# A change to a kernel

A Trainium2 kernel in raw Bass. Each change is traced through the code before it is run; then its result is given, and at the end why.

## The inputs

From the reference program:

~~~python
D_MODEL = 1024
BATCH = 1
SEQ = 256
DEPTH = 2
D_MIX = D_MODEL
HEAD_DIM = 64
M_WIDTH = D_MIX // 2
M_HEAD_DIM = 128
M_HEADS = M_WIDTH // M_HEAD_DIM
M_CHUNK = 64
CONV_W = 4
B_WIDTH = D_MIX // 4
B_HEADS = B_WIDTH // HEAD_DIM
MOBA_BLOCK = 256
MOBA_TOPK = 3
N_WIDTH = D_MIX // 4
N_HEADS = N_WIDTH // HEAD_DIM
CMP_LEN = 32
CMP_STRIDE = 16
CMP_HIDDEN = 128
SEL_BLOCK = 64
SEL_TOPK = 16
WINDOW = 512
Q_BLOCK = 64
D_FF = 4 * D_MODEL
ROPE_THETA = 500000.0
ROT_DIM = HEAD_DIM // 4
NORM_EPS = 1e-6
NEG = -1e30
BIG = 1e9
SPLITS = ((M_WIDTH,) * 4 + (M_HEADS, M_HEADS)
          + (B_WIDTH,) * 3
          + (N_WIDTH,) + (HEAD_DIM,) * 6
          + (3 * N_HEADS,))
D_IN = sum(SPLITS)
SPLIT_POINTS = tuple(int(v) for v in np.cumsum(SPLITS)[:-1])
GRID_W = 64
CTX_LEN = 256
N_MIXERS = 2
N_HEADS_2 = 8
N_KV_HEADS = 2
HEAD_DIM_2 = D_MODEL // N_HEADS_2
KV_REP = N_HEADS_2 // N_KV_HEADS
QKV_DIM = (N_HEADS_2 + 2 * N_KV_HEADS) * HEAD_DIM_2
Q_BLOCK_2 = 128
N_MOD = 6
def setup_inputs(seed=0):
    out = dict(first_inputs(seed))
    for name, value in second_inputs(seed + 1).items():
        if name != "x":
            out[name + "_2"] = value
    return out
def setup_inputs(seed=0):
    import zlib
    import numpy as np
    out = dict(_drawn_inputs(seed))
    spreads = {}
    factors = {'m_norm': 5.06,
     'moba_qk_norm': 8.0,
     'nsa_q_norm': 8.0,
     'nsa_k_norm': 8.0,
     'cmp_pe': 8.0,
     'norm_mix': 3.067,
     'ctx_2': 4.45,
     'norm1_gain_2': 8.0,
     'norm2_gain_2': 8.0,
     'q_norm_gain_2': 8.0,
     'k_norm_gain_2': 8.0,
     'attn_sinks_2': 8.0}
    for name, (base, spread) in spreads.items():
        noise = np.random.default_rng([zlib.crc32(name.encode()), seed]).standard_normal(out[name].shape)
        drawn = base * np.exp(spread * noise) if base else spread * noise
        out[name] = __import__('jax').numpy.asarray(drawn.astype(out[name].dtype))
    for name, factor in factors.items():
        out[name] = (out[name] * factor).astype(out[name].dtype)
    return out
~~~

## The kernel

This version passes the check below. Parts that the changes do not touch are left out, as marked.

~~~python
from collections import namedtuple
from contextlib import ExitStack
import numpy as np
import concourse.bass as bass
from concourse import mybir
P = 128
F32 = mybir.dt.float32
U32 = mybir.dt.uint32
ALU = mybir.AluOpType
ACT = mybir.ActivationFunctionType
AX = mybir.AxisListType.X
D = 1024
KT = D // P
S = 256
NT = S // P
DEPTH = 2
# ... lines 17 to 27 left out
N_MOD = 6
PH, TOPK, NK = 8, 16, 128
NE = NK * NK
GELU_C = 2.0 * float(np.sqrt(2.0 / np.pi))
CONST_COLS = {}
def constant_table():
# ... lines 34 to 47 left out
    half = HD2 // 2
# ... lines 49 to 65 left out
    for group in (parts, late):
        at = 0
# ... lines 68 to 81 left out
class Stage:
    def __init__(self, nc, sems, psum, order, after=None, pairs=4):
        self.nc, self.sems, self.n_sems, self.psum, self.pairs = nc, sems, after.n_sems if after else 0, psum, pairs
        self.at = {g: i for i, g in enumerate(order)}
        assert len(self.at) == len(order)
        self.mm = self.flag()
# ... lines 88 to 93 left out
    def pair(self, g):
        i = self.at[g] % self.pairs
        return self.psum[:, 2 * i:2 * i + 2, :]
    def computed(self, g):
        return self.mm, self.at[g] + 1
    def later(self, g):
        return self.at[g] >= self.pairs
    def freed(self, g):
        return self.out[self.at[g] % self.pairs], self.at[g] // self.pairs
    def empties(self, g):
        return self.out[self.at[g] % self.pairs], 1
    def emptied(self, g):
        return self.out[self.at[g] % self.pairs], self.at[g] // self.pairs + 1
# ... lines 107 to 116 left out
def flat(ap, pattern, **kw):
    return ap.rearrange(pattern, **kw)
# ... lines 119 to 124 left out
def flip(e, out, a, ident):
    return e.transpose(out, a, ident[0:a.shape[0], 0:a.shape[0]])
def matmuls(e, out, terms):
    last = None
# ... lines 129 to 135 stand in the diff
    ident, sel = C("ident"), C("sel").rearrange("p (h m) -> p h m", h=4)
    v = 1 if context else 0
    q_tiles = [2, 3] if context else [0, 1]
    h_tiles = [0, 1, 2, 3] if last else q_tiles
    kinds = [0, 1] if last else [v]
    heads = [(g, h) for g in q_tiles for h in range(H2)]
    n_heads = len(heads)
    order = ["cT"]
    order += [("mA", 0)] + [("mB", c) for c in range(4)] if context else []
    order += [("hT", g) for g in h_tiles]
    qkv = [(c, g) for c in (2, 0, 1) for g in (0, 2) if g in (q_tiles if c < 2 else h_tiles)]
# ... lines 147 to 150 left out
    g0, g1 = q_tiles
    tail = lambda g: [("oT", g), ("wo", g, 0), ("wo", g, 1), ("h2T", g)]
    among = {} if context else dict(zip((9, 10, 12, 16), tail(g0)))
    for i in range(n_heads + 2):
        order += [("s", i)] if i < n_heads else []
        order += [("p", i - 1)] if 0 <= i - 1 < n_heads else []
        order += [("o", i - 2)] if 0 <= i - 2 < n_heads else []
        order += [among[i]] if i in among else []
    order += [("mB", c) for c in range(4, 10)] if context else []
    if context:
        order += [("oT", g) for g in q_tiles]
# ... lines 162 to 168 stand in the diff
    st = Stage(nc, sems, psum, order, pairs=3 if part == "latents" else 4)
    par, late, dve, act_step, c_low, c_exp, c_ready, top_ready, head_exped, kv_saved, x_saved, kv_in, xc_in, xc_ready = st.flags(14)
    gains_in, mods_in, loaded, bias_in, spilled = (st.flags(n) for n in (2, 3, 6, 2, 2))
    m_used, m_added, n_ready, xc_loaded, x_loaded = st.flags(5)
    sumsq, var, rstd, h_ready, y_ready, mx_ready, exped, sink_exped, x_ready, kv_kept = st.flags(10)
    mod, H, hT, Y, QT, work, small = (sb[n] for n in ("mod", "H", "hT2", "Y", "QT2", "work", "small2"))
    crow, gains, qkg, sub, sink = sb["crow"], sb["gains"], sb["qkg"], sb["sub"], sb["sink"]
    h2T = flat(hT[:, :, :], "p k n -> p (k n)")[:, 0:KT * S].rearrange("p (k n) -> p k n", k=KT)
    brow, mrow = ([sb["rows"][:, 2 * a + j, :] for j in range(2)] for a in range(2)) if context else (None, None)
    of_chunk = lambda j: slice(32 * j, 32 * j + 2)
    pbuf = [tuple(work[:, 1536 * j + 512 * a:1536 * j + 512 * (a + 1)] for a in range(3)) for j in range(3)]
    qbuf = [work[:, 3072 + 512 * j:3584 + 512 * j] for j in range(3)]
# ... lines 181 to 185 left out
    nq, nh, n0 = len(q_tiles), len(h_tiles), h_tiles[0]
# ... lines 187 to 203 left out
    ada, wqkv, wo, wq = A["ada_w_2"][layer], A["w_qkv_2"][layer], A["w_o_2"][layer], A["peer_w_q_2"][layer]
# ... lines 205 to 226 left out
    ring = [r.rearrange("p (k n) -> p k n", k=KT) for r in sb["ring"]]
# ... lines 228 to 239 left out
    landed = lambda g: (loaded[slot_of[g][1]], 16 * (turn_of[g] + 1))
    def sync(e):
# ... lines 242 to 246 left out
        for src, g, where in plan:
# ... lines 248 to 251 left out
            e.dma_start(rows_in(g) if g[0] == "mL" else ring[where], src).then_inc(loaded[where], 16)
            if g[0] == "mL" and g[2] == 0:
# ... lines 254 to 256 left out
                e.dma_start(brow[m % 2], A["ada_rows"][layer + m // 3, m % 3]).then_inc(bias_in[m % 2], 16)
            if g == ("mL", 0, 3):
                e.dma_start(whole["x"], A["x"].rearrange("o (t p) d -> p (o t) d", p=P)).then_inc(x_loaded, 16)
            if g == ("mL", 3, 0):
                e.wait_ge(*st.emptied(("QT", 4)))
                e.dma_start(kept["kT"], sb["kTc"][:, :, :]).then_inc(kv_saved, 16)
                e.wait_ge(kv_kept, 1)
                e.dma_start(kept["vc"], sb["vc"][:, :, :]).then_inc(kv_saved, 16)
                e.wait_ge(x_ready, 2 * nq)
                for j in range(2):
                    e.dma_start(kept["xc"][:, j, :], xs[2 + j]).then_inc(x_saved, 16)
        if context:
# ... lines 269 to 271 left out
            e.dma_start(kept["SC"], sb["SC"][:, PH:2 * PH, :].rearrange("p f n -> p (f n)")).then_inc(kv_saved, 16)
            e.wait_ge(x_loaded, 16)
            e.wait_ge(kv_saved, 48)
# ... lines 275 to 281 stand in the diff
        e.dma_start(sub[:, 0:2, :], A["peer_sub_keys_2"][layer].rearrange("a k d -> k a d")).then_inc(par, 16)
        if context:
            e.dma_start(whole["xc"], A["ctx_2"].rearrange("o (t p) d -> p (o t) d", p=P)).then_inc(xc_loaded, 16)
        e.dma_start(gains[:, 0, :], A["norm1_gain_2"][layer:layer + 1, :].to_broadcast([P, D])).then_inc(gains_in[0], 16)
        if not context:
            if part == "latents":
                e.dma_start(sb["kTc"][:, :, :], kept["kT"]).then_inc(kv_in, 16)
                e.dma_start(sb["vc"][:, :, :], kept["vc"]).then_inc(kv_in, 16)
            if last:
                for t in range(NT):
                    e.dma_start(work[:, t * D:(t + 1) * D], kept["xc"][:, t, :]).then_inc(xc_in, 16)
                e.dma_start(work[:, 2 * D:3 * D], kept["mod0"][1:2, 5 * D:6 * D].to_broadcast([P, D])).then_inc(xc_in, 16)
            for k in kinds:
                for j in (1, 0):
                    e.dma_start(mod[:, mod_row(k, j), :], rows[k:k + 1, j, :].to_broadcast([P, D])).then_inc(mods_in[0], 16)
            e.dma_start(mod[:, 2, :], rows[0:1, 2, :].to_broadcast([P, D])).then_inc(mods_in[1], 16)
        e.dma_start(gains[:, 1, :], A["norm2_gain_2"][layer:layer + 1, :].to_broadcast([P, D])).then_inc(gains_in[1], 16)
        for j, name in enumerate(("q_norm_gain_2", "k_norm_gain_2")):
            e.dma_start(qkg[:, j, :], A[name][layer:layer + 1, :].to_broadcast([P, HD2])).then_inc(late, 16)
# ... lines 301 to 360 left out
        for i in range(n_heads + 1):
            if i < n_heads:
                sc, pr, pT = pbuf[i % 3]
                mx, den, ex = (stat[:, 4 * (i % 3) + a:4 * (i % 3) + a + 1] for a in range(3))
# ... lines 365 to 368 left out
                if last:
                    e.activation(pr, sc, ACT.Exp, bias=mx, accum_out=den).then_inc(exped, 1)
                    e.activation(ex, sink[:, h:h + 1], ACT.Exp, bias=mx).then_inc(sink_exped, 1)
                else:
                    e.activation(pr[:, 0:nk], st.pair(("s", i))[:, 0, 0:nk], ACT.Exp, bias=mx, accum_out=den).then_inc(*st.empties(("s", i)))
            if i > 0 and heads[i - 1][1] % 2:
# ... lines 375 to 377 left out
                e.activation(pbuf[(i - 1) % 3][2][:, 0:nk], st.pair(("p", i - 1))[:, 0, 0:nk], ACT.Copy).then_inc(*st.empties(("p", i - 1)))
# ... lines 379 to 382 left out
        if context:
            e.wait_ge(h_ready, 2)
            for c in (4, 5, 6, 7):
                shown(c)
        if context:
            for g in q_tiles:
                transposed(("oT", g))
            for j in range(nq):
                square_of(j)
            for g in q_tiles:
# ... lines 393 to 401 stand in the diff
        if not context:
            return
        for b in range(16):
# ... lines 405 to 407 left out
            e.activation(qbuf[b % 3][:, 0:S], st.pair(("q", b))[:, 0, 0:S], ACT.Copy).then_inc(*st.empties(("q", b)))
            if b in (7, 11, 15):
                spill(3 + (b - 7) // 4)
# ... lines 411 to 417 stand in the diff
                beside.vector(e, steps)
        n_marks = [0]
        def mark():
# ... lines 421 to 423 left out
        more(Beside.STEPS)
# ... lines 425 to 428 left out
        e.tensor_copy(sub[:, 2:4, :].rearrange("p a n -> p (a n)"), st.pair("cT")[:, 0, P:3 * P]).then_inc(*st.empties("cT"))
# ... lines 430 to 461 left out
        def normed(tiles, to, ss, rs_, n_squares, turn, after):
# ... lines 463 to 554 left out
            e.tensor_tensor(to, st.pair(("wo", g, c))[:, 0, :], mod[:, 2, c * 512:(c + 1) * 512], ALU.mult).then_inc(*st.empties(("wo", g, c)))
# ... lines 556 to 571 left out
        for i in range(n_heads + 2):
            if i < n_heads:
                sc, pr, pT = pbuf[i % 3]
                mx, den, ex = (stat[:, 4 * (i % 3) + a:4 * (i % 3) + a + 1] for a in range(3))
# ... lines 576 to 592 left out
            if 0 <= i - 1 < n_heads:
                j = i - 1
                den, ex = (stat[:, 4 * (j % 3) + a:4 * (j % 3) + a + 1] for a in (1, 2))
# ... lines 596 to 621 left out
        if context:
# ... lines 623 to 625 left out
            for c in range(2):
                for g in q_tiles:
                    projected(g, c)
            for j in range(2):
                variance(j)
            for c in range(6, 10):
                e.wait_ge(*st.emptied(("mB", c)))
            e.wait_ge(*own.now)
# ... lines 634 to 639 stand in the diff
            second_norm(1)
            e.wait_ge(mods_in[1], 32)
        if not context:
            return
        e.wait_ge(kv_kept, 1)
        SC, rt, chosen = sb["SC"], sb["rt"], sb["chosen"]
        for b in range(16):
            e.wait_ge(*st.computed(("sc", b)))
            e.tensor_copy(SC[:, :, :].rearrange("p (g h) n -> p g h n", h=PH)[:, :, b // 2, (b % 2) * P:(b % 2 + 1) * P],
# ... lines 649 to 651 left out
                e.wait_ge(n_ready, m - 2)
                biased(m, psum[:, 2 * (m - 3) + 1, :])
            if b % 2:
                e.wait_ge(*st.emptied(("sc", b - 1)))
# ... lines 656 to 672 stand in the diff
            flip(e, ps[:, 0, 8 * k:8 * k + 8], crow[:, k, :], ident)
        flip(e, ps[:, 0, P:2 * P], sub[:, 0, :], ident)
        flip(e, ps[:, 0, 2 * P:3 * P], sub[:, 1, :], ident).then_inc(st.mm, 1)
        def rows_of_weights(m, i, bank):
            g = ("mL", m, i)
            e.wait_ge(*landed(g))
# ... lines 679 to 684 left out
        def modulation(m):
            name = ("mA", m)
            if st.later(name):
                e.wait_ge(*st.freed(name))
            for i in range(4):
                done = rows_of_weights(m, i, st.pair(name)[:, 0, :])
            done.then_inc(st.mm, 1)
        def show(c):
# ... lines 693 to 696 left out
            at = of_chunk(c % 4)
# ... lines 698 to 770 left out
        for i in range(n_heads + 2):
# ... lines 772 to 777 left out
            if 0 <= i - 1 < n_heads:
                j = i - 1
                e.wait_ge(*st.freed(("p", j)))
                if last:
                    e.wait_ge(exped, j + 1)
# ... lines 783 to 786 left out
                done.then_inc(st.mm, 1)
            if i >= 2:
                j = i - 2
                e.wait_ge(*st.freed(("o", j)))
                e.wait_ge(*st.emptied(("p", j)))
                matmuls(e, st.pair(("o", j))[:, 0, 0:HD2], [(pbuf[j % 3][2][:, k * P:(k + 1) * P], val) for k, val in enumerate(values(heads[j][1]))]).then_inc(st.mm, 1)
            rows(1)
            if i in among:
                tail_group(among[i])
                if among[i][0] == "wo" and among[i][2] == 1:
                    mark(4)
        if context:
            for c in range(4, 10):
                show(c)
# ... lines 801 to 810 stand in the diff
            return
        for b in range(17):
            if b < 16:
                g = ("q", b)
                w = weights_of(wq_of(b))
                e.wait_ge(*landed(wq_of(b)))
                e.wait_ge(*st.freed(g))
                matmuls(e, st.pair(g)[:, 0, 0:S], [(w[:, k, wq_cols(b):wq_cols(b) + P], h2T[:, k, :]) for k in range(KT)]).then_inc(st.mm, 1)
            if b > 0:
                g = ("sc", b - 1)
                e.wait_ge(*st.freed(g))
                e.wait_ge(*st.emptied(("q", b - 1)))
                for j in range(2):
                    done = e.matmul(st.pair(g)[:, 0, j * P:(j + 1) * P], qbuf[(b - 1) % 3][:, j * P:(j + 1) * P], sub[:, 2 + (b - 1) % 2, :], start=True, stop=True)
                done.then_inc(st.mm, 1)
            if 1 <= b < 13:
                m, i = 3 + (b - 1) // 4, (b - 1) % 4
                done = rows_of_weights(m, i, psum[:, 2 * (m - 3) + 1, :])
                if i == 3:
# ... lines 830 to 836 stand in the diff
ROWS = 8
BATCH = 4
def routing_buffers(buf):
    rt, at = {}, 0
    for name, n in ROUTE:
        rt[name] = buf[:, at:at + n]
        at += n
    for name in ("v", "ix", "abu", "abf", "ixf", "pick", "idx", "g"):
        rt[name] = rt[name].rearrange("p (a k) -> p a k", k=TOPK)
    for name in ("dots", "w", "w1", "z1", "z2"):
        rt[name] = rt[name].rearrange("p (a k) -> p a k", k=ROWS)
    rt["eq"] = rt["eq"].rearrange("p (a k j) -> p a k j", a=2, j=TOPK)
    for name in ("ix", "tp", "abu", "idx"):
        rt[name] = rt[name].bitcast(U32)
# ... lines 851 to 861 left out
def route_half(e, own, rt, half, scores):
    top16(e, own, rt["v"][:, half, :], rt["ix"][:, half, :], scores, rt["cand2"][:, 0:NK])
def route_sums(e, own, rt, top_ready):
    cand = rt["cand"]
    sums = cand[:, :].rearrange("p (a b) -> p a b", a=TOPK)
    e.wait_ge(*own.now)
    e.tensor_tensor(sums, wide(rt["v"][:, 0, :], [P, TOPK, TOPK], 2), wide(rt["v"][:, 1, :], [P, TOPK, TOPK], 1), ALU.add).then_inc(*own.up())
    top16(e, own, rt["tv"], rt["tp"], cand, rt["cand2"])
    e.wait_ge(*own.now)
    e.tensor_scalar(rt["nm"], rt["tv"][:, 0:1], -1.0, None, ALU.mult).then_inc(top_ready, 1)
# ... lines 872 to 881 left out
    for half in range(2):
        e.tensor_tensor(eq[:, half], wide(abf[:, half, :], [P, TOPK, TOPK], 2), wide(C("iota"), [P, TOPK, TOPK], 1), ALU.is_equal).then_inc(*own.up())
    e.wait_ge(*own.now)
    for half in range(2):
# ... lines 886 to 889 left out
def route_context_head(e, own, rt, C, scores, chosen, q, top_ready, exped, n_exped):
    for half in range(2):
# ... lines 892 to 894 left out
    e.scalar_tensor_tensor(out=chosen["idx"][:, q, :], in0=rt["pick"][:, 0, :], scalar=float(NK), in1=rt["pick"][:, 1, :], op0=ALU.mult, op1=ALU.add).then_inc(*own.up())
    e.wait_ge(exped, n_exped)
    e.reciprocal(rt["z"], rt["z"]).then_inc(*own.up())
    e.wait_ge(*own.now)
    return e.tensor_scalar(chosen["g"][:, q, :], rt["ex"], rt["z"], None, ALU.mult).then_inc(*own.up())
def experts(nc, sems, psum, sb, A, C, xs, layer, front, beside=None):
    turns = [(g, f) for f in range(PH) for g in range(NT)]
    n_rows = len(turns) * TOPK
    slots = sb["slots"]
    ns = len(slots)
    st = Stage(nc, sems, psum, [("acc", g) for g in range(NT)], front.st)
    dve, top_ready, exped, idx_ready, dotted, squared, z_ready, tanh_ready, w_ready, diag_ready, added = st.flags(11)
    q_done, q_copied, sc_done, sc_copied = st.flags(4)
    row_in, wq_in = st.flags(ns), st.flags(2)
    rt, H, SC, mod, diag, qbuf, sub = sb["rt"], sb["H"], sb["SC"], sb["mod"], sb["diag"], sb["qbuf"], sb["sub"]
    hT = flat(sb["hT2"][:, :, :], "p k n -> p (k n)")[:, 0:KT * S].rearrange("p (k n) -> p k n", k=KT)
    table = A["peer_uv"].rearrange("l e d -> (l e) d")
# ... lines 912 to 917 stand in the diff
    ahead = lambda t: t + 4 if t + 4 < 2 * PH else None
    def sync(e):
        front.sync(e)
        front.slot_free(e)
        for f in range(PH):
            if f >= 2:
# ... lines 924 to 951 stand in the diff
            route_half(e, own, rt, half, SC[:, f % 3, g, half * NK:(half + 1) * NK])
        def picks(q):
            route_picks(e, own, rt, C, 1)
            if q >= 4:
                e.wait_ge(added, TOPK * (q - 3))
            pick = rt["pick"]
            e.scalar_tensor_tensor(out=rt["idx"][:, q % 4, :], in0=pick[:, 0, :], scalar=float(NK), in1=pick[:, 1, :], op0=ALU.mult, op1=ALU.add).then_inc(idx_ready, 1)
            e.wait_ge(exped, q + 1)
            e.reciprocal(rt["z"], rt["z"]).then_inc(*own.up())
            e.wait_ge(*own.now)
            e.tensor_scalar(rt["g"][:, q % 4, :], rt["ex"], rt["z"], 0.5, ALU.mult, ALU.mult).then_inc(*own.up())
        def dot(n):
            e.wait_ge(row_in[n % ns], 16 * (n // ns + 1))
            b = n // BATCH
            e.scalar_tensor_tensor(out=u_of(n), in0=u_of(n), scalar=1.0, in1=H[:, turns[n // TOPK][0], :], op0=ALU.mult, op1=ALU.mult,
                                   accum_out=rt["dots"][:, b % 2, n % BATCH:n % BATCH + 1]).then_inc(dotted, 1)
        def weights(b):
            d, z1, z2, w1, w = (rt[x][:, b % 2, 0:BATCH] for x in ("dots", "z1", "z2", "w1", "w"))
            k0 = b * BATCH % TOPK
            e.wait_ge(dotted, BATCH * (b + 1))
            e.tensor_tensor(w1, d, rt["g"][:, b * BATCH // TOPK % 4, k0:k0 + BATCH], ALU.mult).then_inc(*own.up())
            e.wait_ge(squared, b + 1)
            e.scalar_tensor_tensor(out=z1, in0=z1, scalar=GELU_C / 2, in1=d, op0=ALU.add, op1=ALU.mult).then_inc(z_ready, 1)
# ... lines 975 to 997 stand in the diff
                weights(b)
            if ahead(q):
                keep_scores(ahead(q))
        for g in range(NT):
            if g == 0:
                e.wait_ge(added, n_rows)
            e.wait_ge(*own.now)
            e.tensor_tensor(prod.rearrange("p (b n) -> p b n", b=2), st.pair(("acc", g))[:, :, :], mod[:, 2, :].rearrange("p (b n) -> p b n", b=2), ALU.mult).then_inc(*own.up())
# ... lines 1006 to 1017 stand in the diff
        def weights(b):
            d, z1, z2, w = (rt[x][:, b % 2, 0:BATCH] for x in ("dots", "z1", "z2", "w"))
            e.wait_ge(dotted, BATCH * (b + 1))
            e.activation(z1, d, ACT.Square, scale=float(np.sqrt(GELU_C / 2 * 0.044715))).then_inc(squared, 1)
            e.wait_ge(z_ready, b + 1)
            e.activation(z2, z1, ACT.Tanh).then_inc(tanh_ready, 1)
            e.wait_ge(w_ready, b + 1)
            if b >= 4:
# ... lines 1026 to 1059 stand in the diff
            for n in range(b * BATCH, (b + 1) * BATCH):
                g, f = turns[n // TOPK]
                k = n % TOPK
                e.wait_ge(diag_ready, n + 1)
                for half in range(2):
                    done = e.matmul(st.pair(("acc", g))[:, half, :], diag[:, n % (4 * BATCH), :], v_of(n)[:, half * 512:(half + 1) * 512],
                                    start=(f == 0 and k == 0), stop=(f == PH - 1 and k == TOPK - 1))
                done.then_inc(added, 1)
        queries(0)
        queries(1)
# ... lines 1070 to 1085 stand in the diff
            sums(4 * q + 3)
    st.run(sync, scalar, vector, gpsimd, tensor, beside and beside.sems[0])
class Beside:
    SLOTS, GROUPS, AHEAD = 8, 32, 8
    STEPS = NT * PH * TOPK
    EARLY = 144
    def __init__(self, sems, A, C, chosen, H, xc, slots, small, sums):
        self.C, self.chosen, self.H, self.xc, self.sems, self.slots, self.sums = C, chosen, H, xc, sems, slots, sums
        self.table = A["peer_uv"].rearrange("l e (two d) -> (l e two) d", two=2)
# ... lines 1095 to 1098 left out
        self.idx, self.g = ([per_tile(name, t) for t in range(NT)] for name in ("idx", "g"))
        self.columns = flat(xc[:, :, :], "p t n -> p (t n)").rearrange("p (j k c) -> p j k c", j=4, k=16)
        self.row_in = sems[0:8]
        (self.dotted, self.added, self.routed, self.step_sem, self.idx_cast, self.idx_flipped, self.idx_ready, self.z_ready, self.tanh_ready, self.w_ready,
         self.w_flipped, self.wT_ready, self.cleared, self.columns_set, self.summed) = sems[8:23]
        self.own = Tally(self.step_sem)
# ... lines 1105 to 1119 left out
    def placed(self):
        return self.at_vector, self.kept_weights, self.at_tensor
# ... lines 1122 to 1125 left out
    def vector(self, e, steps):
        for n in range(self.at_vector, min(self.at_vector + steps, self.STEPS)):
            t, s = divmod(n, PH * TOPK)
            row = self.landed_row(e, ("u", n))
            e.scalar_tensor_tensor(out=row, in0=row, scalar=1.0, in1=self.H[:, t, :], op0=ALU.mult, op1=ALU.mult, accum_out=self.dots[t][:, s:s + 1]).then_inc(self.dotted, 1)
        self.at_vector = min(self.at_vector + steps, self.STEPS)
# ... lines 1132 to 1140 left out
        own, d, g, z = self.own, self.dots[t], self.g[t], self.z
# ... lines 1142 to 1168 left out
    def tensor(self, e, groups):
        upto = min(self.at_tensor + groups, NT * self.GROUPS)
        for n in range(self.at_tensor, upto):
            t, i = divmod(n, self.GROUPS)
            if i % 16 == 0:
                e.wait_ge(self.columns_set, n // 16 + 1)
            rows = [self.landed_row(e, ("v", 4 * n + j)) for j in range(4)]
            for half in range(2):
                for j in range(4):
                    done = e.matmul(self.sums[32 * j:32 * j + 32, half, :], self.columns[:, j, i % 16, :], rows[j][:, half * 512:(half + 1) * 512], start=(i == 0), stop=(i == self.GROUPS - 1))
            done.then_inc(self.added, 1)
        self.at_tensor = upto
# ... lines 1181 to 1188 left out
    def set_columns(self, e, a):
        t, half = divmod(a, 2)
# ... lines 1191 to 1198 left out
        weights = self.g[t].rearrange("p (j i) -> p j i", j=4)[:, :, 16 * half:16 * half + 16]
        e.tensor_copy(diagonal(half), weights).then_inc(self.columns_set, 1)
    def gather(self, e, i):
        kind, n = self.rows[i]
        if i >= self.SLOTS:
            was, m = self.rows[i - self.SLOTS]
            e.wait_ge(*((self.dotted, m + 1) if was == "u" else (self.added, m // 4 + 1)))
        if kind == "u":
            t, s = divmod(n, PH * TOPK)
            if t and s % TOPK == 0:
                e.wait_ge(self.routed, s // TOPK + 1)
            at = self.idx[t][:, s:s + 1]
        else:
            t, r = divmod(n, 4 * self.GROUPS)
            if r == 0:
                e.wait_ge(self.idx_ready, t + 1)
            token = 32 * (r % 4) + r // 4
            at = self.turned_idx[t][:, token:token + 1]
        e.indirect_dma_start(out=self.slots[i % self.SLOTS], out_offset=None, in_=self.table, in_offset=bass.IndirectOffsetOnAxis(ap=at, axis=0),
                             element_offset=0 if kind == "u" else D).then_inc(self.row_in[i % self.SLOTS], 16)
    def gpsimd(self, e, done):
        dots, weights, groups = done
        over = next((i for i, (kind, n) in enumerate(self.rows) if n >= (dots if kind == "u" else 4 * groups)), len(self.rows))
        while self.at_gpsimd < len(self.actions):
            what, i = self.actions[self.at_gpsimd]
            if i >= over + self.AHEAD if what == "gather" else (i // 2 >= weights or 16 * i > groups):
                break
            (self.gather if what == "gather" else self.set_columns)(e, i)
            self.at_gpsimd += 1
    def landed(self, e):
        for j in range(self.SLOTS):
            e.wait_ge(self.row_in[j], 16 * len(range(j, len(self.rows), self.SLOTS)))
def first_order():
    order = [("hT", 0), ("hT", 1)] + [("qk", i) for i in range(4)] + ["gate", ("nat", 0), "o", "v", "M", "cn", ("nat", 1), "s0", "s1", ("nat", 2)]
# ... lines 1233 to 1240 left out
class Layer:
    def __init__(self, stage, l):
        self.stage, self.l, self.mm, self.flags = stage, l, stage.mm, stage.flags
    def pair(self, g):
        return self.stage.pair((self.l, g))
    def computed(self, g):
        return self.stage.computed((self.l, g))
    def later(self, g):
        return self.stage.later((self.l, g))
    def freed(self, g):
        return self.stage.freed((self.l, g))
    def empties(self, g):
        return self.stage.empties((self.l, g))
    def emptied(self, g):
        return self.stage.emptied((self.l, g))
# ... lines 1256 to 1264 left out
    def scalar(e):
        for b in blocks:
            b.scalar(e)
    def vector(e):
        for b in blocks:
            b.vector(e)
    def gpsimd(e):
        for b in blocks:
            b.gpsimd(e)
    def tensor(e):
        for b in blocks:
            b.tensor(e)
    stage.run(sync, scalar, vector, gpsimd, tensor)
def first_block(stage, loaded, blocks, sb, A, C, x, beside, l, key_scores):
# ... lines 1279 to 1281 left out
    st = Layer(stage, l)
# ... lines 1283 to 1286 left out
    ksq_ready, p_low, p_exp, pc_ready, mx_ready, exped, y_ready, squared, ff2_done, g_ready = st.flags(10)
    copied, pool_step = st.flags(2)
    last = l == DEPTH - 1
    accs = ("accA", "accB")
    top_ready, head_exped, scores_in = st.flags(3)
    later_scores = sb["sq"][:, 0:2 * PH * NK].rearrange("p (f n) -> p f n", f=PH)
    rt = routing_buffers(flat(sb["N"][:, :, :], "p t n -> p (t n)")[:, D:D + ROUTE_COLS])
    hn, arena, attn, sq, N = (sb[n] for n in ("hn", "arena", "attn", "sq", "N"))
    hT = arena[:, 0:2048].rearrange("p (k n) -> p k n", k=KT)
# ... lines 1296 to 1302 left out
    QT = arena[:, 0:3072].rearrange("p (s n) -> p s n", n=S)
# ... lines 1304 to 1315 left out
    half_of = lambda h: slice(64 * (h % 2), 64 * (h % 2) + 64)
    at_small = [0]
    def sm(n, n_rows=P):
# ... lines 1319 to 1357 left out
    landed = lambda name: (loaded[slot_of[name] % 3], 16 * (slot_of[name] // 3 + 1))
# ... lines 1359 to 1389 left out
    def scalar(e):
# ... lines 1391 to 1417 left out
        def natural_copy(c):
            at, n = ((0, 468), (468, 476), (944, 476))[c]
# ... lines 1420 to 1430 left out
        e.activation(rA, rA, ACT.Exp, scale=-1.0).then_inc(act_step, 1)
        e.wait_ge(act_step, 1)
        e.activation(rL, rA, ACT.Ln, bias=1.0).then_inc(l_ready, 1)
# ... lines 1434 to 1440 left out
        for h in range(MH):
            e.activation(W0[:, h, 0:P], W0[:, h, 0:P], ACT.Exp, bias=cc[:, 0, 0, h:h + 1]).then_inc(act_step, 1)
            Mb = flat(st.pair("M"), "p b (h n) -> p (b h) n", h=2)
            tail = e.activation(W0[:, h, P:S], Mb[:, h, P:S], ACT.Exp, bias=cc[:, 0, 0, h:h + 1], scale=-1.0)
# ... lines 1445 to 1456 left out
        def exps(i):
            f, t, nk, sc, pT, mx, den, tmp = unit(i)
            e.wait_ge(mx_ready, i + 1)
            for g in range(4):
                h = 2 * (g % 2) + g // 2
                e.activation(sc[:, g, :], sc[:, g, :], ACT.Exp, bias=mx[:, g:g + 1], accum_out=den[:, h:h + 1]).then_inc(exped, 1)
# ... lines 1463 to 1520 left out
        own = Tally(dve)
# ... lines 1522 to 1659 left out
        def scores(i):
            f, t, nk, sc, pT, mx, den, tmp = unit(i)
            e.wait_ge(*st.computed(("as", i)))
            if i == 2:
                e.wait_ge(*st.computed("cmp"))
                e.wait_ge(*st.computed(("mo", 1)))
            if i >= 3:
                e.wait_ge(*st.computed(("ao", i - 3)))
            s_of = flat(st.pair(("as", i)), "p b (h n) -> p (b h) n", h=2)[:, :, 0:nk]
            e.tensor_tensor(sc, s_of, wide(C("caus")[:, S - nk:S], [P, 4, nk], 1), ALU.add).then_inc(*st.empties(("as", i)))
            e.wait_ge(*st.emptied(("as", i)))
            e.tensor_reduce(mx, sc, AX, ALU.max, negate=True).then_inc(mx_ready, 1)
# ... lines 1672 to 1778 left out
            e.tensor_tensor(xv, xv, st.pair(("wo", c))[:, :, :], ALU.add).then_inc(*st.empties(("wo", c)))
# ... lines 1780 to 1820 left out
    def gpsimd(e):
        pairs = lambda g0, g1: (rs3[:, :, g0:g1], C("m05")[:, 0:NT * (g1 - g0)].rearrange("p (t g) -> p t g", t=NT))
        plain = lambda r, n: (r, C("m05")[0:r.shape[0], 0:n])
        beside.gpsimd(e, beside.marks[l, 0] if gone else (0, 0, 0))
        for t in range(NT):
            e.wait_ge(sumsq, t + 1)
            e.tensor_scalar(rs1[:, t:t + 1], ss1[:, t:t + 1], 1.0 / D, EPS, ALU.mult, ALU.add).then_inc(pool_step, 1)
            e.wait_ge(pool_step, t + 1)
            e.tensor_tensor(rs1[:, t:t + 1], rs1[:, t:t + 1], C("m05")[:, 0:1], ALU.pow).then_inc(rstd, 1)
        for turn, (r, power) in enumerate((pairs(0, 8), pairs(12, NG), plain(ssm, 8), plain(kss, 1), plain(rs2, NT))):
            beside.gpsimd(e, beside.marks[l, turn + 1])
            e.wait_ge(var, turn + 1)
            e.tensor_tensor(r, r, power, ALU.pow).then_inc(rstd, 1)
        if last:
            beside.gpsimd(e, beside.placed())
# ... lines 1836 to 1845 left out
    def tensor(e):
# ... lines 1847 to 1952 left out
        def scores(i):
            f, t, nk, sc, pT, mx, den, tmp = unit(i)
            q0, k0, _ = kinds[f]
            s_of = flat(claim(("as", i)), "p b (h n) -> p (b h) n", h=2)[:, :, 0:nk]
            for q in {0: (0, 1), 2: (2, 3)}.get(i, ()):
                e.wait_ge(*st.emptied(("QT", q)))
            for h in range(4):
                done = e.matmul(s_of[:, 2 * (h % 2) + h // 2, :], QT[half_of(h), q0 + h // 2, t * P:(t + 1) * P], QT[half_of(h), k0(h), 0:nk], start=True, stop=True)
            done.then_inc(st.mm, 1)
# ... lines 1962 to 1968 left out
        def out(i):
# ... lines 1970 to 1972 left out
            for h in range(4):
                at = (2 * (h % 2) + h // 2) * (t + 1)
# ... lines 1975 to 2036 left out
        for b in range(2):
            for t in range(NT):
                for j in range(2):
                    at = 4 * t + 2 * j + b
# ... lines 2041 to 2093 left out
def layer_memory(mem, persistent, part, spare=()):
    sb = dict(persistent)
    context, last = part == "context", part == "last"
# ... lines 2097 to 2100 left out
        sb[name] = mem(name, shape)
    big, ring, work, gains, aux, mod, H = (sb[name] for name in ("scores", "ring", "work", "gains", "aux", "mod", "H"))
    pair = lambda a, j: a[:, 2 * j:2 * j + 2, :].rearrange("p k n -> p (k n)")
# ... lines 2104 to 2107 left out
    sb["late"] = aux[:, 0:n_late]
    sb["kTc"] = aux[:, n_late:n_late + 512].rearrange("p (a n) -> p a n", a=KV2)
    sb["vc"] = aux[:, n_late + 512:n_late + 1024].rearrange("p (t n) -> p t n", t=2)
    if context:
        sb["SC"] = big[:, 0:4096].rearrange("p (f n) -> p f n", n=2 * NK)
        sb["rt"] = routing_buffers(big[:, 4096:4096 + ROUTE_COLS])
        sb["rows"] = mem("rows", [P, 4, 512])
        return sb
    sb["SC"] = big[:, 0:1536].rearrange("p (f g n) -> p f g n", f=3, g=NT)
# ... lines 2117 to 2128 stand in the diff
    sb = {}
    for name, shape in (("hn", [P, NT, D]), ("arena", [P, 8192]), ("N", [P, NT, NAT]), ("sq", [P, NT * NG * HD]),
                        ("attn", [P, 6144]), ("small", [P, 640]), ("pe_rows", [32, P]), ("g6", [P, 6, HD]),
                        ("cw2", [P, 2, HD]), ("cols", [P, KT, 8]), ("kv", [16, 4 * HD])):
        sb[name] = mem(name, shape)
    sb["ring"] = [mem(f"ring{i}", [P, 4096]) for i in range(3)]
    return sb
def build(nc, A, out):
    with ExitStack() as ctx:
        beside_sems = [ctx.enter_context(nc.semaphore(f"beside{i}")) for i in range(23)]
        sems = [ctx.enter_context(nc.semaphore(f"signal{i}")) for i in range(100)]
        psum = ctx.enter_context(nc.psum_tensor("psum", [P, 8, 512], F32))
# ... lines 2141 to 2143 left out
        C = lambda name: consts[:, CONST_COLS[name][0]:CONST_COLS[name][0] + CONST_COLS[name][1]]
# ... lines 2145 to 2147 left out
        dram = lambda name, shape: nc.dram_tensor(f"kept_{name}", shape, F32).ap()
        kept = {"mod0": dram("mod0", (2, N_MOD * D)), "mod1": dram("mod1", (2, N_MOD * D)), "kT": dram("kT", (P, KV2, S)), "vc": dram("vc", (P, 2, KV2 * HD2)),
                "xc": dram("xc", (P, NT, D)), "SC": dram("SC", (P, 2 * PH * NK))}
        with ExitStack() as both:
# ... lines 2152 to 2160 left out
            slots, small = held("slots", [P, 8, D]), held("small", [P, 5 * P])
# ... lines 2162 to 2164 left out
                first_blocks(nc, sems, psum, sb, A, C, x, beside, kept["SC"])
            with ExitStack() as whole:
                spare = [flat(slots[:, 2 * j:2 * j + 2, :], "p k n -> p (k n)") for j in range(4)] + [flat(beside_H[:, :, :], "p t n -> p (t n)")]
                sb = layer_memory(mem(whole, "latents_"), persistent, "latents", spare)
                front = attention(nc, sems, psum, sb, A, C, xs, kept, 0, "latents", beside)
                experts(nc, sems, psum, sb, A, C, xs, 0, front, beside)
        with ExitStack() as whole:
            sb = layer_memory(mem(whole, "last_"), persistent, "last", [flat(xc[:, :, :], "p t n -> p (t n)")])
            front = attention(nc, sems, psum, sb, A, C, xs, kept, 1, "last")
            experts(nc, sems, psum, sb, A, C, xs, 1, front)
        st = Stage(nc, sems, psum, [])
# ... lines 2176 to 2183 left out
def kernel(**inputs):
# ... lines 2185 to 2189 left out
    bias = np.zeros((DEPTH, 3, P, 512), np.float32)
# ... lines 2191 to 2196 left out
    A = {name: nc.dram_tensor(f"in_{name}", a.shape, F32, kind="ExternalInput").ap() for name, a in arrays.items()}
# ... lines 2198 to 2201 left out
~~~

## The check

Each version is built for the chip and then run in the instruction-level simulator with its race detector on. The run must end, and the outputs must be finite and agree with the reference within bounds. A version can fail by a data race, a semaphore race, a deadlock, NaN or inf, wrong values, a read of memory that it has not written, or a refusal by the build. The simulator fills memory that was never written with NaN and refuses most reads of bytes that still belong to an earlier tile.

## Change 1, to the kernel above

~~~diff
--- before.py
+++ after.py
@@ -129,7 +129,7 @@
     for i, (a, b) in enumerate(terms):
         last = e.matmul(out, a, b, start=(i == 0), stop=(i == len(terms) - 1))
     return last
-Front = namedtuple("Front", "st sync scalar vector gpsimd tensor slot_free")
+Front = namedtuple("Front", "st sync scalar vector gpsimd tensor slot_free ring_free normed")
 def attention(nc, sems, psum, sb, A, C, xs, kept, layer, part, beside=None, whole=None):
     context, last = part == "context", part == "last"
     L = lambda name: sb["late"][:, CONST_COLS[name][0]:CONST_COLS[name][0] + CONST_COLS[name][1]]
@@ -162,7 +162,7 @@
         order += [("wo", g, c) for c in range(2) for g in q_tiles]
         order += [("h2T", g) for g in q_tiles]
     else:
-        order += tail(g1)
+        order += ["qe", ("oT", g1), "se"] + tail(g1)[1:]
     for b in range(17) if context else ():
         order += [("q", b)] if b < 16 else []
         order += [("sc", b - 1)] if b > 0 else []
@@ -275,7 +275,7 @@
             e.wait_ge(x_saved, 32)
             e.nop()
     rows = kept[f"mod{layer}"].rearrange("v (j n) -> v j n", j=N_MOD)
-    def scalar(e):
+    def scalar(e, early=None):
         act = Tally(act_step)
         e.dma_start(crow[:, 0, :], A["c_2"].rearrange("o (k p) -> (o k) p", p=P)).then_inc(par, 16)
         e.dma_start(crow[:, 1, :], A["c_ctx_2"].rearrange("(k p) -> k p", p=P)).then_inc(par, 16)
@@ -393,9 +393,11 @@
                 transposed(("h2T", g))
         else:
             transposed(("h2T", g0))
+            early.keep_query(e, gains[:, 1, 0:2 * P])
             transposed(("oT", g1))
             if beside:
                 beside.all_summed(e)
+            early.exps(e)
             square_of(1)
             e.dma_start(mod[:, 2, :], rows[0:1, 5, :].to_broadcast([P, D])).then_inc(mods_in[1], 16)
             transposed(("h2T", g1))
@@ -411,7 +413,7 @@
             if b >= 3 and b % 2:
                 head_exps((b - 3) // 2)
         head_exps(PH - 1)
-    def vector(e):
+    def vector(e, early=None):
         own = Tally(dve)
         def more(steps):
             if beside:
@@ -634,6 +636,7 @@
             for j in range(2):
                 second_norm(j)
         else:
+            early.route(e)
             for c in range(2):
                 projected(g1, c)
             variance(1)
@@ -656,17 +659,19 @@
                 e.wait_ge(*st.emptied(("sc", b)))
                 f = b // 2
                 route_context_head(e, own, rt, C, SC[:, f, :], chosen, f, top_ready, head_exped, f + 1)
-    def gpsimd(e):
+    def gpsimd(e, early=None):
         for turn, (r, n) in enumerate(((rs1, nh), (rs[:, 32:40], 2 * nh), (rs[:, 0:8], 4 * nq), (rs[:, 8:16], 4 * nq), (rs2[:, 0:1], 1), (rs2[:, 1:2], 1))):
             if beside:
                 beside.gpsimd(e, beside.marks[part, turn])
+            if early and turn == 5:
+                if beside:
+                    beside.gpsimd(e, beside.placed())
+                    beside.landed(e)
+                    e.dma_reset()
+                early.gather(e)
             e.wait_ge(var, turn + 1)
             e.tensor_tensor(r[:, 0:n], r[:, 0:n], C("m05")[:, 0:n], ALU.pow).then_inc(rstd, 1)
-        if beside:
-            beside.gpsimd(e, beside.placed())
-            beside.landed(e)
-            e.dma_reset()
-    def tensor(e):
+    def tensor(e, early=None):
         e.wait_ge(par, 64 if context else 48)
         ps = st.pair("cT")
         for k in range(2):
@@ -801,10 +806,13 @@
             for group in [("oT", g) for g in q_tiles] + [("wo", g, c) for c in range(2) for g in q_tiles] + [("h2T", g) for g in q_tiles]:
                 tail_group(group)
         else:
+            early.queries(e)
             for group in tail(g1):
                 if group[0] == "h2T":
                     mark(5)
                 tail_group(group)
+                if group[0] == "oT":
+                    early.scores(e, gains[:, 1, 0:2 * P])
         for g in q_tiles:
             e.wait_ge(*st.emptied(("h2T", g)))
         if not context:
@@ -830,7 +838,7 @@
                     done.then_inc(n_ready, 1)
     if context:
         st.run(sync, scalar, vector, gpsimd, tensor)
-    return Front(st, sync, scalar, vector, gpsimd, tensor, lambda e: e.wait_ge(*st.computed(("qkv", 1, q_tiles[0]))))
+    return Front(st, sync, scalar, vector, gpsimd, tensor, lambda e: e.wait_ge(*st.computed(("qkv", 1, q_tiles[0]))), st.computed(("wo", g1, 1)), (h_ready, nh + nq))
 ROUTE = (("v", 32), ("ix", 32), ("cand", 256), ("cand2", 256), ("tv", 16), ("tp", 16), ("abu", 32), ("abf", 32), ("ixf", 32), ("eq", 512), ("pick", 32),
          ("nm", 1), ("z", 1), ("ex", 16), ("idx", 64), ("g", 64), ("dots", 16), ("w", 16), ("w1", 16), ("z1", 16), ("z2", 16))
 ROUTE_COLS = sum(n for _, n in ROUTE)
@@ -912,6 +920,8 @@
     wq = A["peer_w_q_2"][layer].rearrange("(k p) n -> p k n", p=P)
     wq_half = [sb["ring"][2][:, 2048 * j:2048 * (j + 1)].rearrange("p (k n) -> p k n", k=KT) for j in range(2)]
     bank_q, bank_sc = [psum[:, 4 + j, 0:S] for j in range(2)], [psum[:, 6 + j, 0:S] for j in range(2)]
+    first_tile = lambda b: 1 if b < 2 else 0
+    n_early = sb["n_early"]
     u_of = lambda n: slots[n % ns][:, 0:D]
     v_of = lambda n: slots[n % ns][:, D:2 * D]
     prod = u_of(0)
@@ -924,28 +934,65 @@
                 e.wait_ge(q_done, 2 * f - 2)
             e.dma_start(wq_half[f % 2], wq[:, :, f * S:(f + 1) * S]).then_inc(wq_in[f % 2], 16)
         e.nop()
+    def gather(e, n):
+        q, k = n // TOPK, n % TOPK
+        if k == 0:
+            e.wait_ge(idx_ready, q + 1)
+        if n == n_early:
+            e.wait_ge(*front.ring_free)
+        if n == ns - 2:
+            e.wait_ge(*front.normed)
+        if n >= ns:
+            e.wait_ge(added, n - ns + 1)
+        e.indirect_dma_start(out=slots[n % ns], out_offset=None, in_=table, in_offset=bass.IndirectOffsetOnAxis(ap=rt["idx"][:, q % 4, k:k + 1], axis=0),
+                             element_offset=layer * NE * 2 * D).then_inc(row_in[n % ns], 16)
+    class Early:
+        def queries(e):
+            e.wait_ge(wq_in[0], 16)
+            e.wait_ge(*front.st.emptied(("h2T", 0)))
+            e.wait_ge(*front.st.freed("qe"))
+            for b in range(2):
+                done = matmuls(e, front.st.pair("qe")[:, b, 0:P], [(wq_half[0][:, k, b * P:(b + 1) * P], hT[:, k, 0:P]) for k in range(KT)])
+            done.then_inc(front.st.mm, 1)
+        def keep_query(e, kept):
+            e.wait_ge(*front.st.computed("qe"))
+            e.activation(kept.rearrange("p (b n) -> p b n", b=2), front.st.pair("qe")[:, :, 0:P], ACT.Copy).then_inc(*front.st.empties("qe"))
+        def scores(e, kept):
+            e.wait_ge(*front.st.freed("se"))
+            e.wait_ge(*front.st.emptied("qe"))
+            for b in range(2):
+                done = e.matmul(front.st.pair("se")[:, 0, b * P:(b + 1) * P], kept[:, b * P:(b + 1) * P], sub[:, 2 + b, :], start=True, stop=True)
+            done.then_inc(front.st.mm, 1)
+        def exps(e):
+            e.wait_ge(top_ready, 1)
+            e.activation(rt["ex"], rt["tv"], ACT.Exp, bias=rt["nm"], accum_out=rt["z"]).then_inc(exped, 1)
+        def gather(e):
+            if beside:
+                e.wait_ge(beside.summed, 3)
+            for n in range(n_early):
+                gather(e, n)
     def gpsimd(e):
-        front.gpsimd(e)
-        if beside:
-            e.wait_ge(beside.summed, 3)
-        for n in range(n_rows):
-            q, k = n // TOPK, n % TOPK
-            if k == 0:
-                e.wait_ge(idx_ready, q + 1)
-            if n >= ns:
-                e.wait_ge(added, n - ns + 1)
-            e.indirect_dma_start(out=slots[n % ns], out_offset=None, in_=table, in_offset=bass.IndirectOffsetOnAxis(ap=rt["idx"][:, q % 4, k:k + 1], axis=0),
-                                 element_offset=layer * NE * 2 * D).then_inc(row_in[n % ns], 16)
+        front.gpsimd(e, Early)
+        for n in range(n_early, n_rows):
+            gather(e, n)
         for j in range(ns):
             e.wait_ge(row_in[j], 16 * len(range(j, n_rows, ns)))
         e.dma_reset()
     def vector(e):
-        front.vector(e)
         own = Tally(dve)
+        def route_first(e):
+            e.wait_ge(*front.st.computed("se"))
+            e.tensor_copy(SC[:, 0, 0, :], front.st.pair("se")[:, 0, 0:S]).then_inc(*front.st.empties("se"))
+            e.wait_ge(*front.st.emptied("se"))
+            for half in range(2):
+                route_half(e, own, rt, half, SC[:, 0, 0, half * NK:(half + 1) * NK])
+            route_sums(e, own, rt, top_ready)
+            picks(0)
         def keep_scores(b):
             e.wait_ge(*own.now)
             e.wait_ge(sc_done, b + 1)
-            e.tensor_copy(SC[:, b // 2 % 3, :, (b % 2) * P:(b % 2 + 1) * P], bank_sc[b % 2].rearrange("p (g n) -> p g n", n=P)).then_inc(sc_copied, 1)
+            g = first_tile(b)
+            e.tensor_copy(SC[:, b // 2 % 3, g:, (b % 2) * P:(b % 2 + 1) * P], bank_sc[b % 2].rearrange("p (g n) -> p g n", n=P)[:, g:, :]).then_inc(sc_copied, 1)
         def half_of(q, half):
             g, f = turns[q]
             e.wait_ge(sc_copied, 2 * f + 2)
@@ -975,23 +1022,34 @@
             e.wait_ge(*own.now)
             e.wait_ge(tanh_ready, b + 1)
             e.scalar_tensor_tensor(out=w, in0=z2, scalar=1.0, in1=w1, op0=ALU.add, op1=ALU.mult).then_inc(w_ready, 1)
+        Early.route = route_first
+        front.vector(e, Early)
+        for b in range(2):
+            for r in range(BATCH):
+                dot(b * BATCH + r)
+            weights(b)
         keep_scores(0)
         keep_scores(1)
-        for q in (0, 1):
-            half_of(q, 0)
-            half_of(q, 1)
-            route_sums(e, own, rt, top_ready)
-            picks(q)
-            keep_scores(2 + q)
+        half_of(1, 0)
+        half_of(1, 1)
+        route_sums(e, own, rt, top_ready)
+        picks(1)
+        keep_scores(2)
+        keep_scores(3)
         for q in range(len(turns)):
             more = q + 2 < len(turns)
-            for j in range(TOPK // BATCH):
+            for j in range(2 if q == 0 else 0, TOPK // BATCH):
                 b = TOPK // BATCH * q + j
                 for r in range(BATCH):
                     dot(b * BATCH + r)
-                if more and j < 2:
+                if q == 0 and j == 2:
+                    half_of(2, 0)
+                    half_of(2, 1)
+                if q == 0 and j == 3:
+                    route_sums(e, own, rt, top_ready)
+                if q > 0 and more and j < 2:
                     half_of(q + 2, j)
-                if more and j == 2:
+                if q > 0 and more and j == 2:
                     route_sums(e, own, rt, top_ready)
                 if more and j == 3:
                     picks(q + 2)
@@ -1006,12 +1064,13 @@
             e.wait_ge(*own.now)
             e.tensor_tensor(xs[g], xs[g], prod, ALU.add).then_inc(*own.up())
     def scalar(e):
-        front.scalar(e)
+        front.scalar(e, Early)
         def keep_queries(b):
             e.wait_ge(q_done, b + 1)
             if b >= 2:
                 e.wait_ge(sc_done, b - 1)
-            e.activation(qbuf[b % 2], bank_q[b % 2], ACT.Copy).then_inc(q_copied, 1)
+            at = first_tile(b) * P
+            e.activation(qbuf[b % 2][:, at:], bank_q[b % 2][:, at:], ACT.Copy).then_inc(q_copied, 1)
         def route(q):
             e.wait_ge(top_ready, q + 1)
             e.activation(rt["ex"], rt["tv"], ACT.Exp, bias=rt["nm"], accum_out=rt["z"]).then_inc(exped, 1)
@@ -1026,34 +1085,37 @@
                 e.wait_ge(added, BATCH * (b - 3))
             for r in range(BATCH):
                 e.activation(diag[:, (b % 4) * BATCH + r, :], C("ident"), ACT.Copy, scale=w[:, r:r + 1]).then_inc(diag_ready, 1)
+        weights(0)
         keep_queries(0)
         keep_queries(1)
+        weights(1)
         keep_queries(2)
-        route(0)
         keep_queries(3)
         route(1)
         for q in range(len(turns)):
-            weights(4 * q)
+            if q > 0:
+                weights(4 * q)
             if ahead(q):
                 keep_queries(ahead(q))
-            weights(4 * q + 1)
+            if q > 0:
+                weights(4 * q + 1)
             weights(4 * q + 2)
             if q + 2 < len(turns):
                 route(q + 2)
             weights(4 * q + 3)
     def tensor(e):
-        front.tensor(e)
+        front.tensor(e, Early)
         def queries(b):
-            f = b // 2
+            f, at = b // 2, first_tile(b) * P
             e.wait_ge(wq_in[f % 2], 16 * (f // 2 + 1))
             if b >= 2:
                 e.wait_ge(q_copied, b - 1)
-            matmuls(e, bank_q[b % 2], [(wq_half[f % 2][:, k, (b % 2) * P:(b % 2 + 1) * P], hT[:, k, :]) for k in range(KT)]).then_inc(q_done, 1)
+            matmuls(e, bank_q[b % 2][:, at:], [(wq_half[f % 2][:, k, (b % 2) * P:(b % 2 + 1) * P], hT[:, k, at:]) for k in range(KT)]).then_inc(q_done, 1)
         def scores(b):
             e.wait_ge(q_copied, b + 1)
             if b >= 2:
                 e.wait_ge(sc_copied, b - 1)
-            for j in range(2):
+            for j in range(first_tile(b), 2):
                 done = e.matmul(bank_sc[b % 2][:, j * P:(j + 1) * P], qbuf[b % 2][:, j * P:(j + 1) * P], sub[:, 2 + b % 2, :], start=True, stop=True)
             done.then_inc(sc_done, 1)
         def sums(b):
@@ -1070,16 +1132,19 @@
         if beside:
             e.wait_ge(beside.summed, 3)
         scores(0)
+        scores(1)
+        sums(0)
         queries(2)
-        scores(1)
         queries(3)
+        sums(1)
         scores(2)
         scores(3)
         for q in range(len(turns)):
             if ahead(q):
                 queries(ahead(q))
-            sums(4 * q)
-            sums(4 * q + 1)
+            if q > 0:
+                sums(4 * q)
+                sums(4 * q + 1)
             if ahead(q):
                 scores(ahead(q))
             sums(4 * q + 2)
@@ -2117,12 +2182,16 @@
     sb["rt"] = routing_buffers(big[:, 1536:1536 + ROUTE_COLS])
     sb["diag"] = big[:, 1536 + ROUTE_COLS:3584 + ROUTE_COLS].rearrange("p (k n) -> p k n", n=P)
     sb["qbuf"] = [work[:, 4096 + S * j:4096 + S * (j + 1)] for j in range(2)]
-    slots = [ring[:, j // 2, 2048 * (j % 2):2048 * (j % 2 + 1)] for j in range(4)] + [work[:, 0:2048], work[:, 2048:4096]]
-    slots += [pair(gains, 0), aux[:, 0:2048], pair(mod, 0), *spare]
+    slots = [*spare]
     if last:
         at = 3584 + ROUTE_COLS
-        slots += [mod[:, 3:5, :].rearrange("p k n -> p (k n)"), pair(H, 1), flat(sb["hT2"][:, :, :], "p k n -> p (k n)")[:, 2048:4096]]
+        slots += [mod[:, 3:5, :].rearrange("p k n -> p (k n)"), pair(H, 1)]
         slots += [big[:, at + 2048 * j:at + 2048 * (j + 1)] for j in range(2)]
+    slots += [work[:, 0:2048], work[:, 2048:4096], aux[:, 0:2048]]
+    sb["n_early"] = len(slots)
+    slots += [ring[:, j // 2, 2048 * (j % 2):2048 * (j % 2 + 1)] for j in range(4)]
+    slots += [flat(sb["hT2"][:, :, :], "p k n -> p (k n)")[:, 2048:4096]] if last else []
+    slots += [pair(gains, 0), pair(mod, 0)]
     sb["slots"] = slots
     return sb
 def first_memory(mem):
~~~

### Trace

1. The diff hunk by hunk.
- `Front` gains `ring_free` and `normed`.
- `order` gains `"qe"` and `"se"` (PSUM pairs, `st.mm` counts).
- Front `scalar` gains `keep_query` (writes `gains[:, 1, 0:256]`) and `exps`. Front `vector` gains `early.route` (SC, rt in `big`).
- Front `gpsimd` moves the beside drain ahead of turn 5 and adds 8 gathers. Front `tensor` adds `queries` and `scores`.
- `experts` gets `first_tile`, `n_early`, `gather` and class `Early`. Vector, scalar and tensor prologues are reordered for q = 0.
- `slots` is reordered.

2. Slot list. Latents: `spare` has 4 + 1 = 5 entries, then work, work, aux, giving `n_early` = 8. Ring gives 12, then gains and mod give ns = 14. Last: xc, mod 3:5, H pair, two of big = 5, plus 3 = 8; ring 12, hT2 tail 13, gains and mod 15. The old counts were also 14 and 15, so `st.flags(ns)` takes the same semaphores. `n == ns - 2` is 12 and 13, the gains slot in each case. `n == 8` is the first ring slot. The gates land on the right entries.

3. Names. `Early.gather` calls `gather(e, n)`; a class body is no enclosing scope for its methods, so this is the three-line-gated function in `experts`. `route_first` uses `picks`, defined before `front.vector(e, Early)` runs. The context part calls its functions with `early=None`, and each `early.` use is in a non-context branch or behind `if early`. Context `order` holds `("wo", g1, 1)`, so the new `Front` expression builds.

4. Does the PE issue order match `order`? The loop ends i=16: p15, o14, h2T g0; i=17: o15. Then the code issues qe, oT g1, se, wo 0, wo 1, h2T g1, exactly `["qe", ("oT", g1), "se"] + tail(g1)[1:]`. Each increments `st.mm` once. With three pairs, qe follows o14, oT g1 follows h2T g0, se follows o15, wo 0 follows qe, wo 1 follows oT g1, h2T g1 follows se. Each predecessor gets one `empties`: qe by `keep_query`, se by the vector copy.

5. Can the new front cycle stall? Tensor qe waits for h2T g0 emptied, done by scalar just before `keep_query`. Tensor oT g1 needs only H from the vector loop. Tensor se waits for qe emptied. Vector then copies se, routes, raises `top_ready` to 1 and waits for exped 1 in `picks(0)`. Scalar reaches `early.exps` after oT g1 and `all_summed`. That call could stall if it needed vector work from `projected(g1)`; its body is left out. In the printed vector tail only `projected`, `variance`, `second_norm` and the `mods_in[1]` wait follow the route. Tensor wo 0 and wo 1 need no vector projection to be issued, so beside groups placed up to `mark(5)` remain reachable. No cycle is printed.

6. GpSimd drain before turn 5. The gathers issued up to `placed()` each need the row eight places earlier consumed, and `landed` needs all beside rows arrived. Formerly scalar passed `all_summed` before `square_of(1)`, which feeds variance(1), var = 6; hence beside was already required to end before turn 5's pow. Gather 0 waits `summed` 3 and idx_ready 1, raised before vector's exped wait. Then var 6 follows from vector. The moved block retains its waits.

7. Do early gathers destroy live front data? Slots work 0:4096 held `pbuf`. idx_ready 1 follows se computed; PE starts and completes matmuls in program order per the Trainium skill's TensorE page, so every P·V read is done. Could `projected(g1)` use work as scratch? Its `to` is left out, but `projected(g0)` was placed among heads 9 to 16 while all three pbufs cycled over 0:4608. Scratch there would already collide. Aux holds late tables, kTc and vc, attention inputs consumed by o15 at the latest so far as printed. Mod 3:5 and the H pair in last belong to context tiles.

8. `gains[:, 1, 0:256]` as the kept query: is the norm2 gain still needed by `second_norm(1)`? The norm body is left out. Folding gain into a mod row before tile 0 would make it dead; qe waits h2T g0, hence after second_norm(0). Nothing printed shows a later read. The kept query is read by se, before `normed`, before the gather into gains. SC and rt occupy `big`; whether `big` still holds something for wo is unseen too.

9. Expert prologue. Vector: dots 0–3, weights(0), dots 4–7, weights(1). Rows 0–7 come before the ring gate. Scalar: weights(0), keep_queries 0, 1 (q_done 1, 2), weights(1), keep_queries 2 (q_done 3, sc_done 1), 3. Tensor: queries 0, 1, scores 0, 1, sums(0), queries 2, 3, sums(1), scores 2, 3. sums(0) needs diag 1–4 from weights(0); queries 2 needs q_copied 1; scores 2 needs sc_copied 1 from keep_scores(0) after weights(1). Vector picks(1) needs exped 2 from route(1), after keep_queries(3), q_done 4. All are reachable.

10. weights(0) reads `rt["g"]` written by `picks(0)` with `own.up()`, without `own.now` first. Is it ordered? `e.wait_ge(dotted, 4)` waits on four later Vector instructions. The Vector queue is strict FIFO, and the skill's VectorE page reports that one intervening op or a semaphore removes the stale read. The dotted wait closes it.

11. Tile slices. For b < 2, `at` = 128: matmul, copy and scores use columns 128:256, and keep_scores copies g = 1 only, leaving SC[0, 0] from the early route. half_of(1) waits sc_copied 2. The f=2 weight load waits q_done 2, after PE has passed qe. Middle, q = 0: half_of(2) needs sc_copied 4, met by keep_scores(3); exped 3 comes from route(2) after weights(2). ex is overwritten only after top_ready 2, behind `own.now`. Last: the 256 rows are waited for slot by slot, and acc start stays at `f == 0 and k == 0`.

12. PSUM. Experts' banks 4–7 are first written after h2T g1 is emptied; se and wo were emptied earlier by the vector chain leading to it. Banks 6 and 7 wait for `summed` 3 in latents.

13. Weighing. No fault is established. The riskiest new access is the scalar write into `gains[:, 1, 0:256]`, held behind `e.wait_ge(*front.st.emptied(("h2T", 0)))`, next to the early writes into `big` and work, held behind se. Hidden norm and layout lines leave some doubt; the forecast is a pass.

Verdict before the run: it passes the check (chance of passing: 73 in 100).

### Result

The version passed the check. It also gave the right result on a Trainium2 chip.

## Why change 1 passed

A near version failed with a data race:

~~~text
RaceCondition: Single-core race (core 0)
WRITE(sb_last_hT2) without proper synchronization with prior op READ(sb_last_hT2) which is PE instruction #4137, but this WRITE is only synchronized with PE instructions through #4124. The current op is SDMA packets on SWDGE queue 0 (qPoolDynamic) engines 0,1,2,3,4,5,6,7,8,9,10,11,12,13,14,15 (#771 on engine 0).
Prior Instruction I-18256 :  PE Matmult out=[dt.float32@psum_set+2048:[[4096, 128], [1, 512]]] in=[dt.float32@sb_last_ring_set+6144:[[12288, 128], [1, 512]], dt.float32@sb_last_hT2_set+2176:[[4096, 128], [1, 128]]] start_tensor_calc=False stop_tensor_calc=False tile_size=(128, 128) tile_position=(0, 0) 
[cut]
~~~

From that version to this one:

~~~diff
--- before.py
+++ after.py
@@ -922,5 +922,5 @@
     bank_q, bank_sc = [psum[:, 4 + j, 0:S] for j in range(2)], [psum[:, 6 + j, 0:S] for j in range(2)]
     first_tile = lambda b: 1 if b < 2 else 0
-    n_early = 8
+    n_early = sb["n_early"]
     u_of = lambda n: slots[n % ns][:, 0:D]
     v_of = lambda n: slots[n % ns][:, D:2 * D]
@@ -939,5 +939,5 @@
         if k == 0:
             e.wait_ge(idx_ready, q + 1)
-        if n == ns - 6:
+        if n == n_early:
             e.wait_ge(*front.ring_free)
         if n == ns - 2:
@@ -2186,8 +2186,11 @@
     if last:
         at = 3584 + ROUTE_COLS
-        slots += [mod[:, 3:5, :].rearrange("p k n -> p (k n)"), pair(H, 1), flat(sb["hT2"][:, :, :], "p k n -> p (k n)")[:, 2048:4096]]
+        slots += [mod[:, 3:5, :].rearrange("p k n -> p (k n)"), pair(H, 1)]
         slots += [big[:, at + 2048 * j:at + 2048 * (j + 1)] for j in range(2)]
     slots += [work[:, 0:2048], work[:, 2048:4096], aux[:, 0:2048]]
-    slots += [ring[:, j // 2, 2048 * (j % 2):2048 * (j % 2 + 1)] for j in range(4)] + [pair(gains, 0), pair(mod, 0)]
+    sb["n_early"] = len(slots)
+    slots += [ring[:, j // 2, 2048 * (j % 2):2048 * (j % 2 + 1)] for j in range(4)]
+    slots += [flat(sb["hT2"][:, :, :], "p k n -> p (k n)")[:, 2048:4096]] if last else []
+    slots += [pair(gains, 0), pair(mod, 0)]
     sb["slots"] = slots
     return sb
~~~

In the last part the slot `flat(sb["hT2"][:, :, :], "p k n -> p (k n)")[:, 2048:4096]` was the easy place to break. The near run's message shows a Matmult 512 columns wide that reads `sb_last_hT2` at +2176, beside a ring operand. That is likely a `wo` matmul for `g1`; the message does not name the group.

The near version put this tail at index 3 of the last part's slots: xc, `mod[:, 3:5, :]`, `pair(H, 1)`, then hT2. With `n_early = 8`, gather 3 ran before the `front.ring_free` wait, which stood at `ns - 6` = 9. The indirect DMA could therefore overwrite bytes before PE #4137 had read them, being ordered only through #4124.

Here the early list is xc, mod, H, two of `big`, two of `work` and `aux`: 8 entries. The ring takes 8 to 11, hT2 takes 12, gains and mod take 13 and 14. `if n == n_early: e.wait_ge(*front.ring_free)` waits for `computed(("wo", g1, 1))`. The Pool queue issues gather 12 after that wait, and by the skill's TensorE page matmuls complete in program order, so every earlier PE read is done.

The rule comes from the message: a DMA write over bytes that another engine has read needs a wait, or an all-engine barrier, covering that engine's last prior read. In the latents part hT2's tail is no slot, and both gates stand at 8.

The trace in hindsight. The forecast was right. One slip is in step 3, which calls `gather` three-line-gated: it prints four conditional waits (`idx_ready`, `ring_free`, `normed`, `added`), and nothing rests on that count. Step 2 decided it: it counted 8 early slots, the tail after the ring and the gate at 8. It never asked who still reads hT2's tail, and step 7 checked work, aux, mod and H but not that tail, so the real risk was closed by position only. Step 4 worked the pairs out for three, which is the latents part; the last part uses four and was not traced. Steps 5, 7 and 8 rested on left-out bodies (`all_summed`, `projected`, the norm); step 7's claim that mod and H "belong to context tiles" was a guess. The simulator pass settles those doubts for race and values in the checker; the chip run shows only a right result.

To carry over. When a change splits buffer reuse into ungated and gated parts, list the last reader of each reused buffer in each part of the kernel, and check that its slot index falls behind the wait that covers that reader.
